# A change to a kernel

A Trainium2 kernel in raw Bass. Each change is traced through the code before it is run; then its result is given, and at the end why.

## The inputs

From the reference program:

~~~python
D_MODEL = 1024
BATCH = 1
SEQ = 512
DEPTH = 1
PLE_DIM = 256
MIX_WIDTH = D_MODEL
ATTN_WIDTH = MIX_WIDTH // 2
SGU_WIDTH = MIX_WIDTH - ATTN_WIDTH
HEAD_DIM = 64
N_ATTN_HEADS = ATTN_WIDTH // HEAD_DIM
N_SGU_GROUPS = 4
SGU_GROUP_DIM = SGU_WIDTH // N_SGU_GROUPS
SGU_CHUNK = 128
DILATION_PAIRS = ((128, 1), (512, 4), (2048, 16))
QBLK = 128
D_FF = ((8 * D_MODEL + 3 * 256 - 1) // (3 * 256)) * 256
PROJ_COLS = 3 * ATTN_WIDTH + 2 * SGU_WIDTH
EPS = 1e-6
NEG = -1e30
DEPTH_2 = 2
N_MIXERS = 2
N_A_LAYERS = (DEPTH_2 + 1) // 2
N_B_LAYERS = DEPTH_2 // 2
Q_BLOCK = 128
SB_HEADS = 16
SB_HEAD_DIM = D_MODEL // SB_HEADS
DSA_HEADS = 16
DSA_LATENT = 128
DSA_V_DIM = D_MODEL // DSA_HEADS
IDX_HEADS = 8
IDX_DIM = 64
TOPK_MAX = 256
DSA_IN = DSA_HEADS * DSA_LATENT + DSA_LATENT + IDX_HEADS * IDX_DIM + IDX_DIM + IDX_HEADS
NUM_BUCKETS = 32
MAX_DISTANCE = 128
FFN_DIM = 2816
CONV_W = 3
RMS_EPS = 1e-6
NEG_2 = -1e30
_drawn_inputs = setup_inputs
def setup_inputs(seed=0):
    out = dict(first_inputs(seed))
    for name, value in second_inputs(seed + 1).items():
        if name != "x":
            out[name + "_2"] = value
    return out
def setup_inputs(seed=0):
    import zlib
    import numpy as np
    out = dict(_drawn_inputs(seed))
    spreads = {}
    factors = {'sgu_ln_g': 3.478,
     'sgu_ln_b': 6.822,
     'b_pe_gate': 8.0,
     'ada_b_2': 6.372,
     'norm_mix_2': 6.356,
     'norm_ffn_2': 4.896,
     'dsa_q_norm_2': 8.0,
     'dsa_k_norm_2': 8.0,
     'rel_bias_2': 5.067,
     'ffn_conv_b_2': 8.0}
    for name, (base, spread) in spreads.items():
        noise = np.random.default_rng([zlib.crc32(name.encode()), seed]).standard_normal(out[name].shape)
        drawn = base * np.exp(spread * noise) if base else spread * noise
        out[name] = __import__('jax').numpy.asarray(drawn.astype(out[name].dtype))
    for name, factor in factors.items():
        out[name] = (out[name] * factor).astype(out[name].dtype)
    return out
~~~

## The kernel

This version passes the check below. Parts that the changes do not touch are left out, as marked.

~~~python
from contextlib import ExitStack
import math
import numpy as np
import concourse.bass as bass
from concourse import mybir
F32 = mybir.dt.float32
F32R = mybir.dt.float32r
BF16 = mybir.dt.bfloat16
U32 = mybir.dt.uint32
ACT = mybir.ActivationFunctionType
ALU = mybir.AluOpType
P = 128
S = 512
D = 1024
DC = D // P
TT = S // P
# ... lines 17 to 23 left out
D_HEADS, D_LAT, D_V = 16, 128, 64
IDX_HEADS, IDX_DIM = 8, 64
# ... lines 26 to 34 left out
MOD = 6 * DC
# ... lines 36 to 91 left out
    before = 0
# ... lines 93 to 109 left out
def two_blocks(nc, x_in, p_in, vecs_in, stream_in, ada_in, consts_in, bias_in, onehot_in, rel_in,
               sgu_g_in, sgu_b_in, bs_in, ws_in, c_in, scratch, out):
    ctx = ExitStack()
    def sb(name, shape, dt=F32, stack=None):
        return (stack or ctx).enter_context(nc.sbuf_tensor(name, shape, dt))
    def sem(name):
        return ctx.enter_context(nc.semaphore(name))
    with ctx:
        x = sb("x", [P, DC, S])
        a_hi = sb("a_hi", [P, DC, S], F32R)
# ... lines 120 to 123 left out
        big = sb("big", [P, 24, S])
        tmp = sb("tmp", [P, 4, S])
        with ExitStack() as first:
            y = sb("y", [P, DC, S], F32, first)
            bias = sb("bias", [P, DC, S], F32, first)
        with ExitStack() as second:
            soft = sb("soft", [P, 2 * DC, S], F32, second)
            ctx.push(second.pop_all())
# ... lines 132 to 144 left out
        n_stat = 2 * D_HEADS * TT
        neg_max = sb("neg_max", [P, n_stat])
        den = sb("den", [P, n_stat])
        rden = sb("rden", [P, n_stat])
# ... lines 149 to 158 left out
        with ExitStack() as second:
            probs_t = sb("probs_t", [P, 4, S], F32, second)
            ctx.push(second.pop_all())
        with ExitStack() as first:
            cond = sb("cond", [P, D], F32, first)
        with ExitStack() as second:
            k_lat = sb("k_lat", [P, S], F32, second)
            not_selected = sb("not_selected", [P, TT, S], BF16, second)
# ... lines 167 to 175 stand in the diff
        ones = consts[:, 1, :]
        upper = consts[:, 2, :]
        causal = consts[:, 3, :]
        strict = consts[:, 4, :]
        q_rms = squares[:, 0, 0:5 * D_HEADS * TT].rearrange("p (k n) -> p k n", k=5)
# ... lines 181 to 199 left out
        masks_ready, table_ready = sem("masks_ready"), sem("table_ready")
# ... lines 201 to 205 left out
        scaled_ready, hi_ready, lo_ready, lo_pool_ready = sem("scaled_ready"), sem("hi_ready"), sem("lo_ready"), sem("lo_pool_ready")
# ... lines 207 to 224 left out
        dq_done, q_squared, q_summed, q_scaled, q_scaled_late, q_turned, q_placed, q_placed_late = (
            sem(n) for n in ("dq_done", "q_squared", "q_summed", "q_scaled", "q_scaled_late", "q_turned", "q_placed", "q_placed_late"))
# ... lines 227 to 244 left out
        def low_done(name, c):
            mine = POOL_LOWS.get(name, ())
            if c in mine:
                return lo_pool_ready, POOL_AT[name] + mine.index(c) + 1
            return lo_ready, LOW_AT[name] + sum(k not in mine for k in range(c)) + 1
# ... lines 250 to 258 left out
        def pe_tile(pe, name, j, i, first_bank=0, norm=None):
            s = (START[name] + j) % SPLIT
            pe.wait_ge(split_ready, START[name] + 1 + i)
            counter, value = freed(name, i - 3)
            pe.wait_ge(counter, value)
# ... lines 264 to 271 left out
        def pe_tile_pair(pe, name, j, chunks, high, low, start=True, stop=True, after=None):
# ... lines 273 to 424 left out
        def pe_token_tiles(pe, name, halves=1, split=None, between=None, first_half=0):
            if name != "v" and not first_half:
                pe_begin(pe, name)
            for h in range(first_half, halves):
                for b in range(4):
# ... lines 430 to 433 left out
                    for t, k2 in ([(t, k2) for k2 in range(2) for t in range(TT)] if first else
# ... lines 435 to 444 left out
                        if split and h == t == 0:
                            pe.wait_ge(*low_done(split, k))
# ... lines 447 to 481 left out
        def pe_down(pe, name, n, norm=None):
            def chunk(j, i, start=False):
# ... lines 484 to 487 left out
                for c in (4, 5, 6, 7, 0, 1, 2, 3) if start else range(DC):
                    if start and c == 0:
                        pe_begin(pe, {"down1": "pe_proj", "down2": "qi", "down3": "end"}[name])
                    m = pe_three_passes(pe, bank[c][:], w_hi[:, s, c * P:(c + 1) * P], w_lo[:, s, c * P:(c + 1) * P],
                                        hi, lo, start, False, skip_group_check=True)
# ... lines 493 to 503 left out
            for c in range(DC):
                for i in last:
                    s, j = (START[name] + i) % SPLIT, i % 4
                    m = pe_three_passes(pe, bank[c][:], w_hi[:, s, c * P:(c + 1) * P], w_lo[:, s, c * P:(c + 1) * P],
                                        a_hi[:, j, :], a_lo[:, j, :], False, i == FC - 1, skip_group_check=True)
# ... lines 509 to 512 left out
                if norm and c == DC - 1:
                    pe_sum_group(pe, norm, 0)
        def attention(name, heads):
            sems = {k: sem(f"{name}_{k}") for k in
                    ("scores", "scaled", "masked", "exp", "rden", "normed", "turned", "copied", "copied_fourth", "out", "evac")}
# ... lines 518 to 524 stand in the diff
        def table_buf(n):
            return (square_sum[:, 0, :], square_sum[:, 1, :], squares[:, 1, :], first_rows[:])[n % 4]
        def d_table(h, cols):
            return (y if h < 8 else bias)[:, h % 8, cols - 1::-1]
        index_rows = squares[IDX_DIM:IDX_DIM + IDX_HEADS, 1, :]
        lat_sums = bank[7][:, 0:TT]
        q_sums = squares[:, 0, 5 * D_HEADS * TT:6 * D_HEADS * TT]
        def q_columns(g):
            return slice(4 * TT * g, 4 * TT * (g + 1))
        def q_tokens(g, t):
            return big[:, 4 * (g + 1) + t, :] if g < 3 else probs_t[:, t, :]
        def index_buf(n):
            return probs_t[:, n % 4, :] if n % 8 < 4 else big[:, 12 + n % 4, :]
        def out_bank(h):
            return bank[6 + (h // 2) % 2]
# ... lines 540 to 553 left out
        def a_weights(u):
            return (tmp[:, u % 4, :], y[:, 4 + u % 4, :], big[:, 4 + u % 4, :])[u // 4 % 3]
# ... lines 556 to 561 left out
        def a_copied(u):
            fourths = (u + 1) // 4 - 1
            if u < A_TURNED:
                return a_sems["copied"], u + 1
            return (a_sems["copied_fourth"], fourths) if u % 4 == 3 else (a_sems["copied"], u + 1 - fourths)
        def pe_scores(pe, first):
            for u in (first, first + 1):
                h, i = a_units[u]
                cols = P * (i + 1)
                pe.matmul(a_scores(u)[:, 0:cols], big[half(h), h // 2, i * P:(i + 1) * P],
                          big[half(h), 16 + h // 2, 0:cols], start=True, stop=True).then_inc(a_sems["scores"], 1)
        def pe_turn(pe, u):
            pe.wait_ge(a_sems["normed"], u + 1)
# ... lines 575 to 578 left out
            m.then_inc(a_sems["turned"], 1)
        def pe_first_units(pe, p):
            if p == 3:
                pe_spread(pe, "sgu")
            if p in A_SCORED_AT:
# ... lines 584 to 590 left out
                else:
                    pe.wait_ge(a_sems["normed"], first - 2)
                pe_scores(pe, first)
            if p == 13:
                pe.wait_ge(a_sems["normed"], 10)
# ... lines 596 to 600 left out
        def pe_pairs(pe):
            n = len(a_units)
            pe.wait_ge(a_sems["normed"], A_FIRST)
            for step in range(A_FIRST, n + A_TURN + 2):
# ... lines 605 to 609 left out
                if step + 2 < n and step % 2 == 0:
# ... lines 611 to 613 left out
                    else:
                        pe.wait_ge(a_sems["masked"], step)
# ... lines 616 to 627 left out
        def pe_outputs(pe, u):
            sems, units = a_sems, a_units
# ... lines 630 to 632 left out
            if h >= 4 and i == 0:
                pe.wait_ge(sems["evac"], h // 2 - 1)
            for j in range(i + 1):
                for side in range(2):
# ... lines 637 to 639 left out
                    if j == i:
                        m.then_inc(sems["out"], 1)
        def dve_mask(v, u):
            h, i = a_units[u]
            cols = P * (i + 1)
            v.wait_ge(a_sems["scores"], u + 1)
            if u >= A_FIRST:
                v.wait_ge(a_sems["turned"], u - A_FIRST + 1)
            v.tensor_tensor_reduce(a_weights(u)[:, 0:cols], a_scores(u)[:, 0:cols], bias[:, h, S - cols:S],
                                   -1.0, 3e38, ALU.add, ALU.min, neg_max[:, u:u + 1]).then_inc(a_sems["masked"], 1)
        def dve_norm(v, u):
            cols = P * (a_units[u][1] + 1)
            v.wait_ge(a_sems["exp"], u + 1)
            v.reciprocal(rden[:, u:u + 1], den[:, u:u + 1]).then_inc(a_sems["rden"], 1)
            v.wait_ge(a_sems["rden"], u + 1)
            v.tensor_scalar(a_weights(u)[:, 0:cols], a_exps(u)[:, 0:cols], rden[:, u:u + 1], None,
                            ALU.mult).then_inc(a_sems["normed"], 1)
        def dve_pairs(v):
# ... lines 658 to 673 left out
            for step in range(A_FIRST, n + A_TURN):
# ... lines 675 to 678 left out
                if step - 1 in A_GATING:
                    c = A_GATING.index(step - 1)
                    v.wait_ge(hi_ready, SPLIT_AT["sgu"] + c + 1)
                    v.tensor_tensor(a_lo[:, 4 + c, :], gating(c), f32(a_hi[:, 4 + c, :]), ALU.subtract).then_inc(lo_ready, 1)
                for u in a_turns(step):
                    if u % 4 == 3:
                        cols = P * (a_units[u][1] + 1)
                        v.wait_ge(a_sems["turned"], u + 1)
                        v.wait_ge(a_sems["out"], u - 3)
                        v.tensor_copy(y[:, u % 4, 0:cols], a_turned(u)[:, 0:cols]).then_inc(a_sems["copied_fourth"], 1)
        def act_exp(a, u):
            cols = P * (a_units[u][1] + 1)
            a.wait_ge(a_sems["masked"], u + 1)
            a.activation(a_exps(u)[:, 0:cols], a_weights(u)[:, 0:cols], ACT.Exp, bias=neg_max[:, u:u + 1],
                         scale=-1.0, accum_out=den[:, u:u + 1]).then_inc(a_sems["exp"], 1)
        def act_copy(a, u):
            cols = P * (a_units[u][1] + 1)
            a.wait_ge(a_sems["turned"], u + 1)
            if u >= 4:
                a.wait_ge(a_sems["out"], u - 3)
            a.activation(y[:, u % 4, 0:cols], a_turned(u)[:, 0:cols], ACT.Copy).then_inc(a_sems["copied"], 1)
# ... lines 700 to 704 left out
        def act_pairs(a):
            n = len(a_units)
            def evacuate(c):
                a.wait_ge(a_sems["out"], 8 * c + 8)
                a.activation(big[:, c, :], bank[6 + c % 2][:], ACT.Copy).then_inc(a_sems["evac"], 1)
            for step in range(A_FIRST, n + A_TURN):
                if step < n:
                    act_exp(a, step)
                if step in A_GATING:
                    c = A_GATING.index(step)
                    a.wait_ge(scaled_ready, T_AT["sgu"] + c + 1)
                    a.activation(a_hi[:, 4 + c, :], gating(c), ACT.Copy).then_inc(hi_ready, 1)
                for u in a_turns(step):
                    if u % 4 != 3:
                        act_copy(a, u)
# ... lines 720 to 809 stand in the diff
        B_PAIRS, B_UNITS = B_HEADS // 2, 5
        B_DENSE, B_WEIGHTS = (0, 1), 8
        B_EARLY = 6
        def b_out_bank(c):
            return bank[1 if c < B_PAIRS - 1 else 6]
        def b_place(side, j):
            return ((3 + side, 0), (side, 0), (2, 256 * side), (side, 384))[j]
        def b_bank(side, j):
            return bank[(2 + side, 4 + side, 6 + side, 4 + side)[j]], (0, 0, 0, 384)[j]
        def b_logits(u):
            return last_banks[:, :, 0:256] if u == 2 else bank[(4, 5, None, 2, 3)[u]][:]
        def b_unit(t, u):
            return t[:, u, :].rearrange("p (n s) -> p n s", n=2) if u == 2 else t[:, u, :]
        def b_values(h, j):
            return (tmp, probs_t)[h // 8][:, j, 64 * (h % 8):64 * (h % 8) + 64]
# ... lines 825 to 832 left out
        def pe_stick(pe):
            def logits(c, side, j, first):
                o, at = b_bank(side, j)
                rows = slice(64 * side, 64 * side + 64)
                i = TT - 1 - j
                pe.matmul(o[:, at:at + S - P * j], big[rows, c, i * P:(i + 1) * P], big[rows, 16 + c, 0:S - P * j],
                          start=first, stop=True, skip_group_check=True)
            def mask(side, j):
                o, at = b_bank(side, j)
                own = at + P * (TT - 1 - j)
                return pe.matmul(o[:, own:own + P], strict_b[:], ident_b[:], start=False, stop=True, skip_group_check=True)
            def logits_of_early_queries(c):
# ... lines 845 to 851 left out
                for side in range(2):
                    mask(side, 1)
                    mask(side, 3).then_inc(b_z, 1)
                mask(0, 2)
                mask(1, 2).then_inc(b_z, 1)
            def copied(c):
                pe.wait_ge(b_copied_act, 3 * c)
                pe.wait_ge(b_copied_dve, 2 * c)
            def logits_of_last_queries(c):
# ... lines 861 to 863 left out
                for side in range(2):
                    mask(side, 0).then_inc(b_z, 1)
            def turn(c):
                pe.wait_ge(b_weights, B_UNITS * (c + 1))
                for u in range(B_UNITS):
                    for side in range(2):
                        for j in range(TT):
                            if b_place(side, j)[0] != u:
                                continue
                            o, at = b_bank(side, j)
# ... lines 874 to 877 left out
            def outputs(c):
                copied(c + 1)
                pe.wait_ge(*freed("bqk", 2 * min(c + 2, B_PAIRS)))
                for j in range(TT):
                    for side in range(2):
                        u, at = b_place(side, j)
# ... lines 884 to 921 left out
        def dve_stick(v):
            def left(c, u):
                v.wait_ge(b_keep, B_UNITS * c + u + 1)
                for side in range(2):
                    for j in range(TT):
                        if b_place(side, j)[0] == u:
                            o, at = b_bank(side, j)
                            width = S - P * j
                            keys = o[:, at:at + width][:, ::-1]
# ... lines 931 to 962 left out
        def dve_low_of_bank(v, name, c, b):
            v.wait_ge(*high_done(name, c))
            v.tensor_tensor(a_lo[:, c, :], b[:], f32(a_hi[:, c, :]), ALU.subtract).then_inc(lo_ready, 1)
        def act_stick(a):
# ... lines 967 to 971 left out
            def evacuate(c):
                a.wait_ge(b_out, c + 1)
                if c < B_EARLY:
                    a.activation(big[:, c, :], b_out_bank(c)[:], ACT.Copy).then_inc(b_evac, 1)
                else:
                    a.activation(a_hi[:, c, :], b_out_bank(c)[:], ACT.Copy).then_inc(hi_ready, 1)
# ... lines 978 to 1137 left out
        def dve_diag(v, name, add=True, wait=True):
# ... lines 1139 to 1201 left out
        def act_split_hidden(a, name):
            for t in range(1, FC):
# ... lines 1204 to 1216 left out
                a.activation(a_hi[:, t % 4, :], big[:, t, :], ACT.Copy).then_inc(hi_ready, 1)
        def dve_split_hidden(v, name):
            for t in range(1, FC):
                v.wait_ge(hi_ready, SPLIT_AT[name] + t + 1)
# ... lines 1221 to 1251 left out
        def _(pool):
# ... lines 1253 to 1276 left out
            for n, (high, low) in enumerate(((half_high, half_ready), (high_ready, split_ready))):
# ... lines 1278 to 1280 left out
                pool.tensor_tensor(w_lo[:, 0, part], raw[:, 0, part], f32(w_hi[:, 0, part]), ALU.subtract).then_inc(low, 1)
# ... lines 1282 to 1300 left out
                    scale_queries(pool, g, t).then_inc(q_scaled, 1)
            split_stream(begun, START["out3"] + 3)
            pool.wait_ge(q_scaled_late, TT)
            pool.wait_ge(tables_landed, 32)
            pool.wait_ge(selected, TT)
# ... lines 1306 to 1312 stand in the diff
            split_stream(START["out3"] + 4, N_BLOCKS)
        @block.tensor
        def _(pe):
            pe.wait_ge(zeroed, 1)
            for _ in range(HOLDS):
                pe.matmul(bank[5][:, 0:P], strict_b[:], strict_b[:], start=True, stop=True, skip_group_check=True)
# ... lines 1319 to 1323 left out
            for n in range(2):
                m = pe.matmul(bank[6 + n][0:D_HEADS, 0:SPAN // 2], big_flat[0:BUCKETS + 1, 20 * S + SPAN:20 * S + SPAN + D_HEADS],
# ... lines 1326 to 1355 left out
            pe.wait_ge(*low_done("p", 1))
# ... lines 1357 to 1382 left out
            def index_scores(first):
# ... lines 1384 to 1389 left out
                for n in (first, first + 1):
                    i, h = 1 + n // IDX_HEADS, n % IDX_HEADS
                    cols = P * (i + 1)
                    pe.matmul(bank[(4, 6)[n % 2]][:, 0:cols], big[half(h), 16 + h // 2, i * P:(i + 1) * P],
                              tmp[half(h), 2 + h % 2, 0:cols], start=True, stop=True).then_inc(index_ready, 1)
# ... lines 1395 to 1411 left out
            def turn_queries(g):
                if g == 0:
                    pe.wait_ge(relu_ready, 3 * IDX_HEADS)
                else:
                    pe.wait_ge(q_placed, 4 * g)
                for t in range(TT):
                    pe.wait_ge(*((q_scaled, 4 * g + t + 1) if g < 3 else (q_scaled_late, t + 1)))
                    for h in range(4):
                        m = pe.transpose(bank[(5, 7, 4, 6)[h]][:, t * P:(t + 1) * P], q_tokens(g, t)[:, h * P:(h + 1) * P], ident)
# ... lines 1421 to 1425 left out
            for t in range(TT):
                m = pe.transpose(bank[4][:, t * IDX_HEADS:(t + 1) * IDX_HEADS], index_rows[:, t * P:(t + 1) * P],
                                 ident[IDX_DIM:IDX_DIM + IDX_HEADS, IDX_DIM:IDX_DIM + IDX_HEADS])
            m.then_inc(wi_ready, 1)
            for i in range(D_HEADS):
                dq_block(i // 4, i % 4)
                if i == 0:
                    pe.wait_ge(lat_squared, 1)
                    for t in range(TT):
                        m = pe.matmul(lat_sums[:, t:t + 1], tmp[:, 0, t * P:(t + 1) * P], ones[:, 0:1],
                                      start=t == 0, stop=True, skip_group_check=True)
# ... lines 1437 to 1440 left out
                if i in (8, 12, 14):
                    if i == 8:
                        pe.wait_ge(k_scaled, 1)
                    turn_queries((8, 12, 14).index(i))
# ... lines 1445 to 1450 left out
                    m = pe_three_passes(pe, bank[t][:], lat_hi[:, t * P:(t + 1) * P], lat_lo[:, t * P:(t + 1) * P],
                                        w_hi[:, s, h * S:(h + 1) * S], w_lo[:, s, h * S:(h + 1) * S], True, True)
                    if h == 0 or t < 3:
                        m.then_inc(uv_ready, 1)
            m.then_inc(block_done, 1)
# ... lines 1456 to 1467 stand in the diff
            pe_tiles(pe, "gu3", done=4)
            pe_down(pe, "down3", 2)
        def act_tile(a, name, n, b, dst, func=ACT.Copy, **kw):
            a.wait_ge(block_done, b + 1)
            a.activation(dst, bank[n % 4][:], func, **kw).then_inc(banks_free["act"], 1)
        def act_token_tile(a, name, h, t, dst, func=ACT.Copy, **kw):
# ... lines 1474 to 1480 left out
        def act_conv(a, layer):
            phase = "gu2" if layer == 0 else "gu3"
            a.preload_act_table(ACT.Silu)
            def turn(r, split=False):
                for jj in range(2):
                    a.wait_ge(hidden_ready, layer * FC + jj + 1 + 2 * r)
                    for g in range(2):
# ... lines 1488 to 1490 left out
                        a.activation(tmp[:, n, :], bank[n][:], ACT.Identity, bias=vecs[:, bass.ds(r * 16 + (col + 3), 1)],
                                     scale=vecs[:, bass.ds(r * 16 + (col + 2), 1)]).then_inc(conv_base, 1)
                    counter, value = freed(phase, 2 * jj + 1)
                    a.wait_ge(counter, value + 4 * r)
                    a.activation(tmp[:, 2 * jj, :], tmp[:, 2 * jj, :], ACT.Silu).then_inc(silu_ready, 1)
# ... lines 1496 to 1505 left out
        def act_stream_squares(a, name, n, tile_ready, done):
            for c in range(DC):
# ... lines 1508 to 1510 left out
                a.activation(y[:, c, :], b, ACT.Copy).then_inc(done, 1)
        @block.scalar
        def _(a):
# ... lines 1514 to 1518 left out
            for c in range(DC + 1):
                if c < DC:
                    a.wait_ge(x_landed[c * X_PARTS // DC], 16)
                    a.activation(a_hi[:, c, :], x[:, c, :], ACT.Copy, scale=vec("ln_pre_mix", c)).then_inc(hi_ready, 1)
# ... lines 1523 to 1526 left out
            a.dma_start(big[0:BUCKETS, 20:22, :].rearrange("p c s -> p (c s)")[:, SPAN:SPAN + D_HEADS], rel_in).then_inc(onehot_landed, 16)
# ... lines 1528 to 1533 left out
            a.dma_start(bias[:], bias_in).then_inc(bias_landed, 16)
# ... lines 1535 to 1540 left out
            a.activation(first_rows[:], rstd_bank[:], ACT.Copy).then_inc(first_spread, 1)
            a.wait_ge(rel_row, 1)
            for n in range(2):
                a.activation(y_flat[0:D_HEADS, n * (SPAN // 2):(n + 1) * (SPAN // 2)], bank[6 + n][0:D_HEADS, 0:SPAN // 2],
                             ACT.Copy).then_inc(rel_copied, 1)
            a.wait_ge(rel_copied, 2)
            a.dma_start(scratch, y_flat[0:D_HEADS, 0:SPAN]).then_inc(rel_stored, 16)
# ... lines 1548 to 1653 left out
            a.activation(index_rows, bank[0][IDX_DIM:IDX_DIM + IDX_HEADS, :], ACT.Copy).then_inc(wi_rows, 1)
            a.activation(tmp[64:P, 3, :], bank[0][0:64, :], ACT.Copy).then_inc(banks_free["act"], 1)
# ... lines 1656 to 1661 left out
            def token_copies(g):
                for t in range(TT):
# ... lines 1664 to 1667 left out
                    a.activation(q_tokens(g, t), bank[t][:], ACT.Copy).then_inc(banks_free["act"], 1)
            def token_squares(g, t):
# ... lines 1670 to 1672 left out
                for h in range(4):
                    n = 4 * TT * g + 4 * t + h
                    m = a.activation(tmp[:, t % 2, h * P:(h + 1) * P], q_tokens(g, t)[:, h * P:(h + 1) * P], ACT.Square,
                                     accum_out=q_sums[:, n:n + 1])
# ... lines 1677 to 1680 left out
            def place_queries(g, heads=range(4)):
                for h in heads:
                    a.wait_ge(q_turned, 4 * g + h + 1)
                    a.activation(big[:, 4 * g + h, :], bank[(5, 7, 4, 6)[h]][:], ACT.Copy).then_inc(q_placed, 1)
            a.wait_ge(block_done, START["lat"] + 1)
            a.activation(tmp[:, 0, :], bank[3][:], ACT.Square).then_inc(lat_squared, 1)
            a.activation(lat_hi[:], bank[3][:], ACT.Copy).then_inc(lat_split, 1)
            a.activation(k_lat[:], bank[3][:], ACT.Copy).then_inc(banks_free["act"], 1)
            a.wait_ge(wi_ready, 1)
            a.activation(wi[:].rearrange("p t h -> p (t h)"), bank[4][:, 0:TT * IDX_HEADS], ACT.Copy,
                         scale=IDX_HEADS ** -0.5).then_inc(wi_taken, 1)
# ... lines 1692 to 1722 left out
            for h in range(2):
                if h:
                    q_root(3)
                    a.preload_act_table(ACT.Exp)
                for t in range(TT):
                    if h == 0 or t < 3:
                        a.wait_ge(uv_ready, 4 * h + t + 1)
# ... lines 1730 to 1739 stand in the diff
        def dve_ada(v, m, column, factors=None):
            w = y_flat[:, m * D:(m + 1) * D]
            v.tensor_tensor_reduce(w, w, cond[:] if factors is None else factors, 1.0, 0.0, ALU.mult, ALU.add, column).then_inc(ada_done, 1)
        def dve_ada_column(v, n):
            v.wait_ge(ada_landed[n % 4], 16 * (n // 4 + 1))
            dve_ada(v, n % 4, mods[:, n:n + 1])
        def dve_conv(v, layer):
            phase = "gu2" if layer == 0 else "gu3"
            def turn(r, split=False):
                for jj in range(2):
                    for g in range(2):
# ... lines 1751 to 1753 left out
                        v.scalar_tensor_tensor(tmp[:, n, 1:S], bank[n][:, 0:S - 1], vecs[:, bass.ds(r * 16 + (col + 1), 1)],
                                               tmp[:, n, 1:S], ALU.mult, ALU.add).then_inc(conv_step, 1)
                        v.wait_ge(conv_step, layer * 2 * FC + n + 1 + 4 * r)
                        v.scalar_tensor_tensor(tmp[:, n, 2:S], bank[n][:, 0:S - 2], vecs[:, bass.ds(r * 16 + col, 1)],
                                               tmp[:, n, 2:S], ALU.mult, ALU.add).then_inc(banks_free["dve"], 1)
                    counter, value = freed(phase, 2 * jj + 2)
                    v.wait_ge(counter, value + 4 * r)
                    v.wait_ge(silu_ready, FC + layer * FC + jj + 1 + 2 * r)
                    v.tensor_tensor(big[:, bass.ds(r * 2 + jj, 1), :].rearrange("p o s -> p (o s)"), tmp[:, 2 * jj, :],
                                    tmp[:, 2 * jj + 1, :], ALU.mult).then_inc(hidden_ready, 1)
# ... lines 1764 to 1768 left out
        def dve_residual(v, update, layer, which, ready, norm=None):
            for c in range(DC):
                ready(c)
                v.scalar_tensor_tensor(x[:, c, :], bank[c][:], mod(layer, which, c), x[:, c, :], ALU.mult,
                                       ALU.add).then_inc(x_ready, 1)
# ... lines 1774 to 1777 left out
        def dve_residual_halves(v, update, layer, which):
            def add_tile(c, o, cols):
                v.scalar_tensor_tensor(x[:, c, cols], o, mod(layer, which, c), x[:, c, cols], ALU.mult, ALU.add).then_inc(x_ready, 1)
# ... lines 1781 to 1791 left out
        def dve_halved_norm(v, name, gain, shift, whole_tile, late_tiles):
            group = square_sum[:, GROUP_AT[name] % 2, :]
            def add_piece(p):
# ... lines 1795 to 1802 left out
                v.tensor_tensor(dst, half_sum[:, cols], squares[:, added % 2, cols], ALU.add).then_inc(sq_added, 1)
# ... lines 1804 to 1808 left out
            def scale(h, c):
# ... lines 1810 to 1813 left out
            def low(h, c):
                v.wait_ge(hi_ready, SPLIT_AT[name] + DC * h + c + 1)
                v.scalar_tensor_tensor(a_lo[:, c, tokens_of(h)], scaled_half(c), shift(c), f32(a_hi[:, c, tokens_of(h)]), ALU.add,
                                       ALU.subtract).then_inc(lo_ready, 1)
# ... lines 1818 to 1850 left out
        def _(v):
# ... lines 1852 to 2012 left out
            for n in range(4):
                layer, which = n // 2, (1, 4)[n % 2]
                name = ("norm_mix_2", "norm_ffn_2")[n % 2]
                at = layer * MOD + which * DC
                v.scalar_tensor_tensor(gains[:, n, :], mods[:, at:at + DC], 1.0, vec(name, layer * DC, DC), ALU.add,
                                       ALU.mult).then_inc(mods_ready, 1)
            def gate(o, p, c, tiles, cols):
# ... lines 2020 to 2022 left out
                v.tensor_tensor(x[:, c:c + tiles, cols], x[:, c:c + tiles, cols], o, ALU.add).then_inc(x_ready, tiles)
# ... lines 2024 to 2034 left out
            v.wait_ge(*low_done("mix1", DC - 2))
            v.wait_ge(*low_done("mix1", DC - 1))
# ... lines 2037 to 2041 left out
            def index_add(n):
# ... lines 2043 to 2050 left out
                v.scalar_tensor_tensor(big[:, 20 + i, 0:cols], index_buf(n)[:, 0:cols], wi[:, i, h:h + 1], big[:, 20 + i, 0:cols],
                                       ALU.mult, ALU.add).then_inc(index_added, 1)
            def top_round(n):
                i, turn = 1 + n // (TOPK // 8), n % (TOPK // 8)
                cols = P * (i + 1)
                scores = big[:, 20 + i, 0:cols]
# ... lines 2057 to 2060 left out
                v.max(top8[:], scores).then_inc(top_step, 1)
                v.wait_ge(top_step, 2 * n + 1)
                v.match_replace(scores, top8[:], scores, TAKEN).then_inc(top_step, 1)
                if turn == TOPK // 8 - 1:
                    v.wait_ge(top_step, 2 * n + 2)
                    v.tensor_scalar(not_selected[:, i, 0:cols], scores, TAKEN, NEG, ALU.not_equal, ALU.mult).then_inc(selected, 1)
# ... lines 2067 to 2072 left out
            v.tensor_tensor(lat_lo[:], k_lat[:], f32(lat_hi[:]), ALU.subtract).then_inc(lat_split, 1)
            v.wait_ge(k_rstd_ready, 1)
            v.scalar_tensor_tensor(k_lat[:], k_lat[:], kq_gain[:, 0:1], rstd_bank[:], ALU.mult, ALU.mult).then_inc(k_scaled, 1)
# ... lines 2076 to 2089 left out
            for t in range(2, TT):
                v.wait_ge(*freed("dq", 4 * 3 + t + 1))
                for h in range(4):
                    n = 4 * TT * 3 + 4 * t + h
                    q = q_tokens(3, t)[:, h * P:(h + 1) * P]
                    v.tensor_tensor_reduce(tmp[:, 2 + t % 2, h * P:(h + 1) * P], q, q, 1.0, 0.0, ALU.mult, ALU.add, q_sums[:, n:n + 1]).then_inc(q_summed, 1)
            v.wait_ge(q_summed, 4 * 2)
            v.wait_ge(q_squared, 4 * 3 + 2)
            q_inverse(3)
            for t in range(TT):
                scale_queries(v, 3, t).then_inc(q_scaled_late, 1)
            for h in range(2, 4):
# ... lines 2102 to 2109 stand in the diff
            dve_residual(v, "down3", 1, 5, lambda c: wait_down(v, 2, c))
def constant_tiles():
    i = np.arange(P)
    row, col = i[:, None], i[None, :]
    tiles = {"ident": row == col, "ones": np.ones((P, P)), "upper": col >= row,
# ... lines 2115 to 2133 left out
def tile_blocks(w):
    k, n = w.shape
    return w.reshape(k // P, P, n // P, P).transpose(2, 1, 0, 3).reshape(n // P, P, k)
def token_blocks(w):
    k, n = w.shape
# ... lines 2139 to 2141 left out
def pair_blocks(w):
    n = w.shape[1] // 2
# ... lines 2144 to 2203 left out
~~~

## The check

Each version is built for the chip and then run in the instruction-level simulator with its race detector on. The run must end, and the outputs must be finite and agree with the reference within bounds. A version can fail by a data race, a semaphore race, a deadlock, NaN or inf, wrong values, a read of memory that it has not written, or a refusal by the build. The simulator fills memory that was never written with NaN and refuses most reads of bytes that still belong to an earlier tile.

## Change 1, to the kernel above

~~~diff
--- before.py
+++ after.py
@@ -167,9 +167,9 @@
             lat_hi = sb("lat_hi", [P, S], F32R, second)
             lat_lo = sb("lat_lo", [P, S], F32R, second)
             ctx.push(second.pop_all())
-        bank = [ctx.enter_context(nc.psum_tensor(f"bank{i}", [P, S], F32)) for i in range(6)]
-        last_banks = ctx.enter_context(nc.psum_tensor("bank6", [P, 2, S], F32))
-        bank += [last_banks[:, i, :] for i in range(2)]
+        two_banks = [ctx.enter_context(nc.psum_tensor(f"bank{i}", [P, 2, S], F32)) for i in range(0, 8, 2)]
+        bank = [two_banks[i // 2][:, i % 2, :] for i in range(8)]
+        last_banks = two_banks[3]
         rstd_bank = bank[5]
         cond_bank = last_banks[:].rearrange("p n s -> p (n s)")
         ident = consts[:, 0, :]
@@ -518,7 +518,7 @@
             units = [(2 * pair + side, i) for pair in range(heads // 2) for i in range(TT) for side in range(2)]
             return sems, units
         a_sems, a_units = attention("a", A_HEADS)
-        d_sems, d_units = attention("d", D_HEADS)
+        d_units = [(2 * pair + side, i) for pair in range(D_HEADS // 2) for i in range(TT) for side in range(2)]
         masked_units = [(h, i) for h, i in d_units if i]
         def prepared(h, i):
             return masked_units.index((h, i))
@@ -720,90 +720,106 @@
                     elif u >= 11 and u % 8 == 3:
                         evacuate(u // 8 - 1)
             evacuate(A_HEADS // 2 - 1)
-        def score_bank(u):
-            return bank[(0, 1, 2, 4)[u % 4]]
-        D_NORM, D_TURN, D_COPY, D_OUT, D_HIGH, D_LOW = 2, 4, 3, 5, 9, 11
-        def pe_attention(pe, sems, units, queries, keys, values, probs, evacuated, ready=()):
-            n = len(units)
+        D_STEPS = [(c, i) for c in range(D_HEADS // 2) for i in range(TT)]
+        D_TURN, D_OUT = 2, 4
+        D_NORM, D_COPY, D_EVACUATE = 1, 3, 5
+        d_scores, d_masked, d_exp, d_rden, d_normed, d_turned, d_copied, d_out = (
+            sem(f"d_{k}") for k in ("scores", "masked", "exp", "rden", "normed", "turned", "copied", "out"))
+        def d_place(q):
+            i = D_STEPS[q][1]
+            if i < 2:
+                return bank[i].rearrange("p (n s) -> p n s", n=2)[:, :, 0:P * (i + 1)]
+            return two_banks[i - 1][:, :, 0:P * (i + 1)]
+        def d_ready(q, side):
+            return 2 * q + (2 if D_STEPS[q][1] < 2 else side + 1)
+        def d_weights(t, q):
+            return t[:, 2 * (q % 2):2 * (q % 2) + 2, 0:P * (D_STEPS[q][1] + 1)]
+        def d_statistic(t, q, side=0, n=1):
+            at = n_stat // 2 + 2 * q + side
+            return t[:, at:at + n]
+        def pe_attention(pe):
+            n = len(D_STEPS)
             for step in range(n + D_OUT):
                 if step < n:
-                    h, i = units[step]
+                    c, i = D_STEPS[step]
                     cols = P * (i + 1)
-                    if step >= 4:
-                        pe.wait_ge(sems["normed"], step - 3)
-                    if step == 3:
-                        for counter, value in ready:
-                            pe.wait_ge(counter, value)
-                    pe.matmul(score_bank(step)[:, 0:cols], queries(h, i), keys(h, cols), start=True, stop=True).then_inc(sems["scores"], 1)
-                if D_TURN <= step < n + D_TURN:
-                    u = step - D_TURN
-                    h, i = units[u]
-                    pe.wait_ge(sems["normed"], u + 1)
-                    if u >= 2:
-                        pe.wait_ge(sems["copied"], u - 1)
-                    for j in range(i + 1):
-                        m = pe.transpose(bank[(3, 5)[u % 2]][:, j * P:(j + 1) * P], tmp[:, u % 4, j * P:(j + 1) * P], ident)
-                    m.then_inc(sems["turned"], 1)
-                u = step - D_OUT
-                if u >= 0 and u % 2:
-                    h, i = units[u]
-                    pe.wait_ge(sems["copied"], u + 1)
-                    if h >= 4 and i == 0:
-                        pe.wait_ge(*evacuated(h // 2 - 2))
+                    if step >= TT:
+                        pe.wait_ge(d_copied, step - TT + 1)
+                    if step == TT - 1:
+                        pe.wait_ge(q_placed, 14)
+                        pe.wait_ge(q_placed_late, 2)
+                    for side in range(2):
+                        pe.matmul(d_place(step)[:, side, :], big[:, 2 * c + side, i * P:(i + 1) * P], k_lat[:, 0:cols],
+                                  start=True, stop=True, skip_group_check=True).then_inc(d_scores, 1)
+                q = step - D_OUT
+                if q >= 0:
+                    c, i = D_STEPS[q]
+                    pe.wait_ge(d_copied, q + 1)
+                    if c >= 2 and i == 0:
+                        pe.wait_ge(*low_done("dattn", c - 2))
                     for j in range(i + 1):
                         for side in range(2):
-                            o = out_bank(h)[64 * side:64 * side + 64, i * P:(i + 1) * P]
-                            m = pe.matmul(o, values(h - 1 + side, j), probs(u - 1 + side)[:, j * P:(j + 1) * P], start=j == 0, stop=j == i)
-                            if j == i:
-                                m.then_inc(sems["out"], 1)
-        def dve_attention(v, sems, units, tables, base, low, prepared):
-            n = len(units)
-            for step in range(n + D_LOW):
-                u = step - D_LOW
-                if u >= 0 and units[u][0] % 2 and units[u][1] == TT - 1:
-                    low(v, units[u][0] // 2)
+                            h = 2 * c + side
+                            m = pe.matmul(out_bank(h)[64 * side:64 * side + 64, i * P:(i + 1) * P],
+                                          big[:, 16 + 2 * j + h // 8, 64 * (h % 8):64 * (h % 8) + 64],
+                                          d_weights(probs_t, q)[:, side, j * P:(j + 1) * P], start=j == 0, stop=j == i)
+                    m.then_inc(d_out, 1)
+                q = step - D_TURN
+                if 0 <= q < n:
+                    pe.wait_ge(d_normed, q + 1)
+                    for side in range(2):
+                        for j in range(D_STEPS[q][1] + 1):
+                            m = pe.transpose(d_place(q)[:, side, j * P:(j + 1) * P], d_weights(tmp, q)[:, side, j * P:(j + 1) * P], ident)
+                    m.then_inc(d_turned, 1)
+        def dve_attention(v):
+            n = len(D_STEPS)
+            for step in range(n + D_EVACUATE):
                 if step < n:
-                    h, i = units[step]
+                    c, i = D_STEPS[step]
                     cols = P * (i + 1)
-                    v.wait_ge(sems["scores"], step + 1)
-                    table = tables(h, cols)
-                    if i:
-                        v.wait_ge(table_ready, prepared(h, i) + 1)
-                        table = table_buf(prepared(h, i))[:, 0:cols]
-                    b = score_bank(step)[:, 0:cols]
-                    v.tensor_tensor_reduce(b, b, table, -1.0, 3e38, ALU.add, ALU.min,
-                                           neg_max[:, base + step:base + step + 1]).then_inc(sems["masked"], 1)
-                u = step - D_NORM
-                if 0 <= u < n:
-                    h, i = units[u]
-                    cols = P * (i + 1)
-                    v.wait_ge(sems["exp"], u + 1)
-                    v.reciprocal(rden[:, base + u:base + u + 1], den[:, base + u:base + u + 1]).then_inc(sems["rden"], 1)
-                    v.wait_ge(sems["rden"], u + 1)
-                    if u >= 4:
-                        v.wait_ge(sems["turned"], u - 3)
-                    v.tensor_scalar(tmp[:, u % 4, 0:cols], score_bank(u)[:, 0:cols], rden[:, base + u:base + u + 1], None,
-                                    ALU.mult).then_inc(sems["normed"], 1)
-        def act_attention(a, sems, units, probs, base, evacuate):
-            n = len(units)
-            for step in range(n + D_HIGH):
+                    for side in range(2):
+                        h = 2 * c + side
+                        v.wait_ge(d_scores, d_ready(step, side))
+                        table = d_table(h, cols)
+                        if i:
+                            v.wait_ge(table_ready, prepared(h, i) + 1)
+                            table = table_buf(prepared(h, i))[:, 0:cols]
+                        b = d_place(step)[:, side, :]
+                        v.tensor_tensor_reduce(b, b, table, -1.0, 3e38, ALU.add, ALU.min,
+                                               d_statistic(neg_max, step, side)).then_inc(d_masked, 1)
+                q = step - D_NORM
+                if 0 <= q < n:
+                    v.wait_ge(d_exp, 2 * q + 2)
+                    v.reciprocal(d_statistic(rden, q, n=2), d_statistic(den, q, n=2)).then_inc(d_rden, 1)
+                    v.wait_ge(d_rden, q + 1)
+                    if q >= 2:
+                        v.wait_ge(d_turned, q - 1)
+                    scores = d_place(q)
+                    v.tensor_tensor(d_weights(tmp, q), scores, d_statistic(rden, q, n=2).unsqueeze(2).broadcast_to(list(scores.shape)),
+                                    ALU.mult).then_inc(d_normed, 1)
+                q = step - D_EVACUATE
+                if q >= 0 and D_STEPS[q][1] == TT - 1:
+                    dve_low_of_bank(v, "dattn", D_STEPS[q][0], out_bank(2 * D_STEPS[q][0]))
+        def act_attention(a):
+            n = len(D_STEPS)
+            for step in range(n + D_EVACUATE):
+                q = step - D_COPY
+                if 0 <= q < n:
+                    a.wait_ge(d_turned, q + 1)
+                    if q >= 2:
+                        a.wait_ge(d_out, q - 1)
+                    a.activation(d_weights(probs_t, q), d_place(q), ACT.Copy).then_inc(d_copied, 1)
                 if step < n:
-                    cols = P * (units[step][1] + 1)
-                    b = score_bank(step)[:, 0:cols]
-                    a.wait_ge(sems["masked"], step + 1)
-                    a.activation(b, b, ACT.Exp, bias=neg_max[:, base + step:base + step + 1],
-                                 scale=-1.0, accum_out=den[:, base + step:base + step + 1]).then_inc(sems["exp"], 1)
-                u = step - D_COPY
-                if 0 <= u < n:
-                    cols = P * (units[u][1] + 1)
-                    a.wait_ge(sems["turned"], u + 1)
-                    if u >= 4:
-                        a.wait_ge(sems["out"], u - 3)
-                    a.activation(probs(u)[:, 0:cols], bank[(3, 5)[u % 2]][:, 0:cols], ACT.Copy).then_inc(sems["copied"], 1)
-                u = step - D_HIGH
-                if u >= 0 and units[u][0] % 2 and units[u][1] == TT - 1:
-                    a.wait_ge(sems["out"], u + 1)
-                    evacuate(a, units[u][0] // 2)
+                    for side in range(2):
+                        b = d_place(step)[:, side, :]
+                        a.wait_ge(d_masked, d_ready(step, side))
+                        a.activation(b, b, ACT.Exp, bias=d_statistic(neg_max, step, side),
+                                     scale=-1.0, accum_out=d_statistic(den, step, side)).then_inc(d_exp, 1)
+                q = step - D_EVACUATE
+                if q >= 0 and D_STEPS[q][1] == TT - 1:
+                    c = D_STEPS[q][0]
+                    a.wait_ge(d_out, q + 1)
+                    a.activation(a_hi[:, c, :], out_bank(2 * c)[:], ACT.Copy).then_inc(hi_ready, 1)
         b_z, b_take, b_keep, b_left, b_weights, b_turned, b_copied_act, b_copied_dve, b_out, b_evac, b_high_pool = (
             sem(f"b_{k}") for k in ("scores", "take", "keep", "left", "weights", "turned", "copied_act", "copied_dve", "out", "evac", "high_pool"))
         y_flat = y[:].rearrange("p c s -> p (c s)")
@@ -1306,7 +1322,7 @@
             for n, (h, i) in enumerate(masked_units):
                 cols = P * (i + 1)
                 if n >= 4:
-                    pool.wait_ge(d_sems["masked"], d_units.index(masked_units[n - 4]) + 1)
+                    pool.wait_ge(d_masked, d_units.index(masked_units[n - 4]) + 1)
                 pool.tensor_tensor(table_buf(n)[:, 0:cols], d_table(h, cols), not_selected[:, i, 0:cols], ALU.add).then_inc(table_ready, 1)
                 if n == 3:
                     split_stream(START["out3"] + 3, START["out3"] + 4)
@@ -1456,12 +1472,7 @@
             turn_queries(3)
             pe.wait_ge(*freed("uv", 8))
             pe.wait_ge(q_placed, 12)
-            pe_attention(pe, d_sems, d_units,
-                         lambda h, i: big[:, h, i * P:(i + 1) * P],
-                         lambda h, cols: k_lat[:, 0:cols],
-                         lambda h, j: big[:, 16 + 2 * j + h // 8, 64 * (h % 8):64 * (h % 8) + 64],
-                         lambda u: probs_t[:, u % 4, :],
-                         lambda c: low_done("dattn", c), ready=((q_placed, 14), (q_placed_late, 2)))
+            pe_attention(pe)
             pe_tiles(pe, "out3", "dattn", end=4)
             pe_late_halves(pe, "out3", "ffn1")
             pe_early_halves(pe, "gu3", "ffn1", "out3")
@@ -1730,10 +1741,8 @@
                     else:
                         a.wait_ge(block_done, START["uv"] + 1)
                     a.activation(big[:, 16 + 2 * t + h, :], bank[t][:], ACT.Copy).then_inc(banks_free["act"], 1)
-            def d_evacuate(a, c):
-                a.activation(a_hi[:, c, :], bank[6 + c % 2][:], ACT.Copy).then_inc(hi_ready, 1)
             place_queries(3, range(2))
-            act_attention(a, d_sems, d_units, lambda u: probs_t[:, u % 4, :], n_stat // 2, d_evacuate)
+            act_attention(a)
             act_halved_norm(a, "out3", "ffn1", lambda c: mod(1, 3, c))
             act_conv(a, 1)
             act_split_hidden(a, "down3")
@@ -2102,8 +2111,7 @@
                 v.wait_ge(q_turned, 12 + h + 1)
                 v.tensor_copy(big[:, 12 + h, :], bank[(5, 7, 4, 6)[h]][:]).then_inc(q_placed_late, 1)
             v.wait_ge(tables_landed, 32)
-            dve_attention(v, d_sems, d_units, d_table, n_stat // 2, prepared=prepared,
-                          low=lambda v, c: dve_low_of_bank(v, "dattn", c, bank[6 + c % 2]))
+            dve_attention(v)
             dve_halved_norm(v, "ffn1", lambda c: gains[:, 3, c:c + 1], lambda c: mod(1, 3, c), *dve_residual_halves(v, "out3", 1, 2))
             dve_conv(v, 1)
             dve_split_hidden(v, "down3")
~~~

### Trace

**Step 1, the hunks in order.**
- PSUM: six single tensors and one pair become four `[P, 2, S]` pairs. `bank[0..7]` are views, `last_banks = two_banks[3]`.
- `d_sems` goes; `d_units` is built inline in the same order.
- The body of pe/dve/act attention is rewritten: 32 steps (c, i) instead of 64 units. Banks 0 to 5 hold scores and transposes; 6 and 7 hold outputs; `tmp` and `probs_t` are used as two pairs of slots. There are eight new semaphores.
- The Pool wait becomes `d_masked`.
- Three call sites are replaced; `d_evacuate` goes.

**Step 2, the PSUM views.** `bank[k]` is `two_banks[k // 2][:, k % 2, :]`, 512 fp32 = 2 KiB, so each view is one bank and the total stays at eight. Earlier, `bank[6]` and `bank[7]` were already such views and were used with `[:]` and slices, as in `bank[6 + n][0:D_HEADS, 0:SPAN // 2]`, so printed uses of `bank[0..5]` and `rstd_bank[:]` keep a form already in service. `cond_bank` and `b_logits` still see a `[P, 2, S]` tensor. Uses in left-out lines are not visible.

**Step 3, places and indices.** For q = 4c+i:
- i=0 uses bank 0, sides at columns 0 and 256, width 128.
- i=1 uses bank 1, width 256 per side, filling 512.
- i=2 uses banks 2 and 3, width 384.
- i=3 uses banks 4 and 5, width 512.

Each matmul stays inside one bank. Statistics go at 64 + 2q + side; the last is 64+62+1 = 127 of `n_stat` = 128. `d_weights` takes slots 0:2 for even q and 2:4 for odd.

**Step 4, can two engines meet in a shared bank at i<2?** `d_ready` gives 2q+2 for both sides there. DVE therefore masks only after both matmuls, and ACT exponentiates only after both masks. Norm waits `d_exp` 2q+2. For q=5: scores 12, masked 12, exp 12. For i≥2 the value is 2q+side+1, and side 0 and side 1 are in different banks, so DVE on bank 2 beside PE on bank 3 is no collision. The Trainium skill's PSUM page puts the hazard at bank × quadrant, which these waits separate.

**Step 5, transposes written over the scores.** PE waits `d_normed` q+1 and writes `d_place(q)`. DVE's read is over by that increment, and ACT's exp before it. ACT then copies after `d_turned` q+1; the increment sits on the last transpose, and matmuls complete in order. Next scores in the same banks are at step q+4, behind `d_copied` step-3 = q+1. Closed by `pe.wait_ge(d_copied, step - TT + 1)`.

The second `start=True` in bank 0 clears bits, not data, and nothing accumulates onto the scores or transposes. The bits do no harm.

**Step 6, SBUF slots.** `tmp`: norm q≥2 waits `d_turned` q-1, meaning step q-2 has been transposed out of that pair. `probs_t`: copy q≥2 waits `d_out` q-1, so outputs of q-2 are complete; `d_out` rises once per step on the last matmul of side 1. For q=2 both values are 1, and for q=31 both are 30.

At q=0, `tmp[:, 0:2]` may hold squares from ACT's `token_squares`; ACT issued these before exp 0, and DVE waits `d_exp` 2. Slots 2 and 3 were written by DVE itself behind `q_summed`. `probs_t` held `q_tokens(3, t)`, read by `turn_queries(3)` earlier on PE; ACT's first copy is behind `d_turned` 1, later on PE.

**Step 7, entry.** Steps 0 to 2 write banks 0 to 3, which held the uv tiles; `freed("uv", 8)` stands before. Step 3 writes banks 4 and 5, which held turned queries h=2 and h=0. It waits `q_placed_late` 2 and `q_placed` 14 at `step == TT - 1`. Outputs start at step 4 in bank 6 (h=3's) and later bank 7 (h=1's), covered by the same waits. Heads 12 to 15 are read first at step 24. `q_placed` 12 covers heads 0 to 11.

**Step 8, the output banks.** At c≥2, i=0 PE waits `low_done("dattn", c - 2)`, the last DVE reader of bank 6+c%2. ACT's high waits `d_out` q+1 with q = 4c+3, so the whole group is in. DVE's low waits `high_done`. Order of c stays 0 to 7, eight increments each on `hi_ready` and `lo_ready`, as before. The sides write partitions 0-63 and 64-127, different quadrants, so each `start` clears only its own side's bits.

**Step 9, do the queues close a cycle?** PE step s needs copy(s-4), in ACT step s-1. That lies behind exp(s-2), which needs PE scores of s-2. The copy needs turned(s-4) and out(s-6), both in PE step s-2. Turn(s-2) in PE step s needs DVE step s-1, thus scores s-1, exp(s-2) and turned(s-4). Low for c-2 is in DVE step 4c, needing ACT step 4c and scores 4c; PE wants it at step 4c+4. All point backwards. First trip: PE step 4 waits copied 1, ACT step 3, behind exp 2 and turn 0 of PE step 2. Tail: n+4 = 36 PE steps end with output 31; ACT and DVE run 37 and end with high and low of c=7.

**Step 10, Pool tables.** DVE masks in step, side order, which equals `d_units` order, u = 2q+side. The Pool wait `d_units.index(masked_units[n - 4]) + 1` is then the completed mask that last read that buffer. DVE waits `table_ready` prepared+1 with one writer. For n=4, (0,3), Pool waits for unit (0,1), index 2, value 3; DVE reaches it in step 1 with tables 1 and 2 ready. No cycle.

**Step 11, operands.** The norm `tensor_tensor` has one PSUM input and one SBUF input, `rden[P,2]` stretched with a zero step to `[P,2,cols]`; output is SBUF of the same shape. One PSUM tensor input is allowed on VectorE. `d_rden` q+1 stands between reciprocal and reader, so the stale same-engine read the skill's Vector page warns of is shut out. The two-bank reads are on DVE and ACT, and the skill's advanced page states trn2 may read multiple banks in one instruction. That the builder has `unsqueeze` is not visible here.

**Step 12, exit.** After the loop `out3` tiles reuse banks 0 to 3. PE's last output waited `d_copied` 32, so every score bank is read out. `tmp` is next written by the conv, behind later projections.

**Step 13, weighing.** No fault follows from the printed lines. The riskiest new access is the transpose back into the score bank and its reuse four steps later, closed by `d_normed` q+1 and `d_copied` step-3. Remaining risk lies in left-out users of removed names and in the broadcast operand. The forecast is that it passes.

Verdict before the run: it passes the check (chance of passing: 87 in 100).

### Result

The version passed the check. It also gave the right result on a Trainium2 chip.

## Why change 1 passed

A near version failed with a data race:

~~~text
PsumBankConflict: PSUM bank conflict (core 0): DVE READ(bank0) and the earlier PE WRITE(bank0) both use PSUM bank 0, partitions 0-31, and nothing orders them: the earlier instruction is PE instruction #6562 and engine DVE is only synchronized with PE instructions through #6561.
Prior Instruction I-5883 :  PE Matmult out=[dt.float32@bank0_set+256:[[1024, 128], [1, 128]]] in=[dt.float32@k_lat_set:[[512, 128], [1, 128]], dt.float32@big_set+512:[[12288, 128], [1, 128]]] start_tensor_calc=True stop_tensor_calc=True tile_size=(128, 128) tile_position=(0, 0)  update:S[d_scores]++1
[cut]
~~~

From that version to this one:

~~~diff
--- before.py
+++ after.py
@@ -731,4 +731,6 @@
                 return bank[i].rearrange("p (n s) -> p n s", n=2)[:, :, 0:P * (i + 1)]
             return two_banks[i - 1][:, :, 0:P * (i + 1)]
+        def d_ready(q, side):
+            return 2 * q + (2 if D_STEPS[q][1] < 2 else side + 1)
         def d_weights(t, q):
             return t[:, 2 * (q % 2):2 * (q % 2) + 2, 0:P * (D_STEPS[q][1] + 1)]
@@ -778,5 +780,5 @@
                     for side in range(2):
                         h = 2 * c + side
-                        v.wait_ge(d_scores, 2 * step + side + 1)
+                        v.wait_ge(d_scores, d_ready(step, side))
                         table = d_table(h, cols)
                         if i:
@@ -811,5 +813,5 @@
                     for side in range(2):
                         b = d_place(step)[:, side, :]
-                        a.wait_ge(d_masked, 2 * step + side + 1)
+                        a.wait_ge(d_masked, d_ready(step, side))
                         a.activation(b, b, ACT.Exp, bias=d_statistic(neg_max, step, side),
                                      scale=-1.0, accum_out=d_statistic(den, step, side)).then_inc(d_exp, 1)
~~~

At `i < 2` both sides of a step share one bank: `d_place` returns `bank[i].rearrange("p (n s) -> p n s", n=2)`, so side 1 starts at column 256 of side 0's bank. PE increments `d_scores` once per side. DVE's mask of side 0 would be free to run after the first increment while PE still writes side 1 into that bank.

The near version did this with `v.wait_ge(d_scores, 2 * step + side + 1)`. Its message names a PE write at `bank0_set+256`, 128 columns, with `big_set+512` (head 1, query block 0) as an operand: step 0, side 1. DVE was synchronized only through #6561, one instruction short, because its wait was for 1.

`d_ready` returns `2 * q + 2` when `i < 2`, so step 0 waits for 2 on both sides. ACT's wait on `d_masked` uses the same function, which keeps ACT's exp of side 0 off DVE's mask of side 1; the cut message shows only the PE/DVE pair. For `i >= 2` the sides lie in different banks, so `side + 1` suffices.

The rule is the PSUM page's: two engines may not use one bank and quadrant at once, even in disjoint columns. The message reports the same conflict.

The trace in hindsight. Step 4 decided it: it named the shared bank at `i < 2`, and its counts for q=5 (scores 12, masked 12, exp 12) recount correctly. 

Step 6 closes `tmp[:, 0:2]` on ACT having "issued these before exp 0" together with DVE's wait for `d_exp` 2; the printed `v.wait_ge(q_squared, 4 * 3 + 2)` on DVE, before the attention, is likely a guard too, though the increment of `q_squared` is left out. Steps 7 and 12 lean partly on left-out lines for the uv tiles and for what follows the loop.

The pass settles Step 11's doubt about `unsqueeze` and the broadcast operand. The run on the chip gave the right result too.

To carry over. When two outputs that had separate PSUM banks are packed into one bank and quadrant, check that each other engine's access to that bank is ordered with all the writes into it, not only with those to the columns it uses.
